# A change to a kernel

A Trainium2 kernel in Tile. Each change is traced through the code before it is run; then its result is given, and at the end why.

## The inputs

From the reference program:

~~~python
D_MODEL = 1024
BATCH = 1
SEQ = 256
DEPTH = 2
N_MIXERS = 2
A_CONFIGS = ((128, 1), (512, 4), (2048, 16))
A_GROUPS = len(A_CONFIGS)
A_HEADS = 16
A_HEAD_DIM = D_MODEL // A_HEADS
A_WIDTH = A_HEADS * A_HEAD_DIM
N_BUCKETS = 32
MAX_DISTANCE = 2048
B_HEADS = 4
B_DK = D_MODEL // 2 // B_HEADS
B_DV = D_MODEL // B_HEADS
B_QK = B_HEADS * B_DK
B_V = B_HEADS * B_DV
B_GATE_RANK = 16
B_TAU = 16.0
B_CHUNK = 64
B_IN = 2 * B_QK + B_V + B_GATE_RANK + B_V
D_FF = 2816
CONV_W = 3
EPS = 1e-6
NEG_INF = -1e30
N_A = (DEPTH + 1) // 2
N_B = DEPTH // 2
kernel_name = "hybrid_dilated_gla_convffn"
_drawn_inputs = setup_inputs
def setup_inputs(seed: int = 0) -> dict:
    key = jax.random.key(seed)
    ks = jax.random.split(key, 24)
    f32 = jnp.float32
    nrm = lambda k, shape, s: jax.random.normal(k, shape, f32) * s
    D = D_MODEL
    return {
        "x": nrm(ks[0], (BATCH, SEQ, D), 1.0),
        "c": nrm(ks[1], (BATCH, D), 1.0),
        "w_in_a": nrm(ks[2], (N_A, D, A_GROUPS * 3 * A_WIDTH), D ** -0.5),
        "w_out_a": nrm(ks[3], (N_A, A_WIDTH, D), A_WIDTH ** -0.5),
        "rel_bias": nrm(ks[4], (N_BUCKETS, A_GROUPS * A_HEADS), 0.5),
        "w_in_b": nrm(ks[5], (N_B, D, B_IN), D ** -0.5),
        "w_gate_b": nrm(ks[6], (N_B, B_GATE_RANK, B_QK), B_GATE_RANK ** -0.5),
        "b_gate_b": nrm(ks[7], (N_B, B_QK), 0.1),
        "gnorm_b": 1.0 + nrm(ks[8], (N_B, B_DV), 0.02),
        "w_out_b": nrm(ks[9], (N_B, B_V, D), B_V ** -0.5),
        "norm_mix": 1.0 + nrm(ks[10], (DEPTH, D), 0.02),
        "norm_ffn": 1.0 + nrm(ks[11], (DEPTH, D), 0.02),
        "w_ada": nrm(ks[12], (DEPTH, D, 6 * D), 0.5 * D ** -0.5),
        "b_ada": nrm(ks[13], (DEPTH, 6 * D), 0.02),
        "w_up": nrm(ks[14], (DEPTH, D, 2 * D_FF), D ** -0.5),
        "conv_w": nrm(ks[15], (DEPTH, CONV_W, 2 * D_FF), CONV_W ** -0.5),
        "conv_b": nrm(ks[16], (DEPTH, 2 * D_FF), 0.02),
        "w_down": nrm(ks[17], (DEPTH, D_FF, D), D_FF ** -0.5),
        "norm_final": 1.0 + nrm(ks[18], (D,), 0.02),
    }
def setup_inputs(seed=0):
    import zlib
    import numpy as np
    out = dict(_drawn_inputs(seed))
    spreads = {}
    factors = {'b_gate_b': 6.001,
     'gnorm_b': 8.0,
     'norm_mix': 6.756,
     'norm_ffn': 6.659,
     'conv_b': 6.834,
     'norm_final': 2.894}
    for name, (base, spread) in spreads.items():
        noise = np.random.default_rng([zlib.crc32(name.encode()), seed]).standard_normal(out[name].shape)
        drawn = base * np.exp(spread * noise) if base else spread * noise
        out[name] = __import__('jax').numpy.asarray(drawn.astype(out[name].dtype))
    for name, factor in factors.items():
        out[name] = (out[name] * factor).astype(out[name].dtype)
    return out
~~~

## The kernel

This version passes the check below.

~~~python
import math
from contextlib import ExitStack, contextmanager
import numpy as np
import concourse.bass as bass
import concourse.tile as tile
from concourse import mybir
from concourse.masks import make_identity
from concourse._compat import with_exitstack
F32 = mybir.dt.float32
EXP_LN = "natural_log_exp_and_others"
F32R = mybir.dt.float32r
U32 = mybir.dt.uint32
AF = mybir.ActivationFunctionType
ALU = mybir.AluOpType
P = 128
D = 1024
T = 256
KT = D // P
E = 64
NPAIR = 8
NG = 3
FF = 2816
NFF = FF // P
NH_B = 4
CH = 64
EPS = 1e-6
NEG = -1e30
CONFIGS = ((128, 1), (512, 4), (2048, 16))
N_BUCKETS = 32
MAX_DISTANCE = 2048
ROWS = ((0, 512), (2, 256), (1, 256))
NROW = 1024
BCOLS = 2 * P + T + 1
C_BADA = 0
C_NMIX = C_BADA + 96
C_NFFN = C_NMIX + 16
C_NFIN = C_NFFN + 16
C_CW = C_NFIN + 8
C_CB = C_CW + 2 * 3 * 44
C_BG = C_CB + 2 * 44
C_GN = C_BG + 4
C_END = C_GN + 2
ADA_ORDER = [x for kt in range(KT) for x in ((0, kt), (1, kt))]
ADA_ORDER += [(2, kt) for kt in range(KT)]
ADA_ORDER += [x for kt in range(KT) for x in ((3, kt), (4, kt))]
ADA_ORDER += [(5, kt) for kt in range(KT)]
@with_exitstack
def trunk(ctx: ExitStack, tc: tile.TileContext, I, out):
    nc = tc.nc
    PSUM = bass.MemoryType.PSUM
    const = ctx.enter_context(tc.tile_pool(name="const", bufs=1))
    state = ctx.enter_context(tc.tile_pool(name="state", bufs=1))
    wraw = ctx.enter_context(tc.tile_pool(name="wraw", bufs=4))
    wspl = ctx.enter_context(tc.tile_pool(name="wspl", bufs=3))
    tmp = ctx.enter_context(tc.tile_pool(name="tmp", bufs=3))
    psum = ctx.enter_context(tc.tile_pool(name="psum", bufs=2, space=PSUM))
    dram = ctx.enter_context(tc.tile_pool(name="dram", bufs=1, space=bass.MemoryType.DRAM))
    cycle = iter("pstpstst" * 1000)
    def bank(name="ps", tag=None):
        tag = tag or next(cycle)
        return psum.tile([P, 512], F32, tag=tag, name=name, bufs={"p": 2, "s": 3, "t": 3}[tag])
    mm = nc.tensor.matmul
    def exp_ln_after(last):
        with tc.issue_after(last.ins):
            nc.scalar.preload_act_table_set(EXP_LN)
    c_row = wspl.tile([P, 2048], F32, tag="whi", name="c_row")
    nc.sync.dma_start(c_row[:1, :D], I["c"])
    x_all = state.tile([P, KT, T], F32, name="x_all")
    x = [x_all[:, kt, :] for kt in range(KT)]
    for i in range(2):
        nc.sync.dma_start(x_all[:, 4 * i : 4 * i + 4, :], I["xT"][:, 4 * i : 4 * i + 4, :])
    small = const.tile([P, C_END], F32, name="small")
    nc.sync.dma_start(small, I["small"])
    def col(at):
        return small[:, at : at + 1]
    ones_row = const.tile([1, P], F32, name="ones_row")
    nc.vector.memset(ones_row, 1.0)
    ones_d = const.tile([P, P], F32, name="ones_d")
    nc.vector.memset(ones_d, 1.0 / D)
    ones_v = const.tile([P, P], F32, name="ones_v")
    nc.vector.memset(ones_v, 1.0 / 256)
    eps = const.tile([P, 1], F32, name="eps")
    nc.vector.memset(eps, EPS)
    ident = const.tile([P, P], F32, name="ident")
    make_identity(nc, ident)
    c_bc = const.tile([P, D], F32, name="c_bc")
    for n in range(2):
        ps = bank("cb", "t")
        mm(ps, ones_row, c_row[:1, 512 * n : 512 * n + 512], start=True, stop=True)
        silu = nc.scalar.activation(c_bc[:, 512 * n : 512 * n + 512], ps, AF.Silu)
    exp_ln_after(silu)
    mod = {}
    def ada_chunk(l, n, engines="vv"):
        raw = wraw.tile([P, 2048], F32, tag="raw", name="ada_raw")
        nc.sync.dma_start(raw, I["w_ada"][l, n])
        for s in range(2):
            piece, kt = ADA_ORDER[2 * n + s]
            dot = tmp.tile([P, 1], F32, tag="dot", name="dot", bufs=4)
            w = raw[:, D * s : D * s + D]
            if engines[s] == "v":
                nc.vector.tensor_tensor_reduce(
                    w, w, c_bc, op0=ALU.mult, op1=ALU.add, scale=1.0, scalar=0.0, accum_out=dot,
                )
            else:
                nc.gpsimd.tensor_tensor(w, w, c_bc, op=ALU.mult)
                nc.scalar.activation(w, w, AF.Identity, accum_out=dot)
            m = state.tile([P, 1], F32, tag=f"mod{l}{piece}{kt}", name="mod")
            b = col(C_BADA + 48 * l + 8 * piece + kt)
            if piece in (1, 4):
                g = col((C_NMIX if piece == 1 else C_NFFN) + 8 * l + kt)
                sc = tmp.tile([P, 1], F32, tag="sc", name="sc", bufs=4)
                nc.vector.tensor_scalar(sc, dot, b, 1.0, op0=ALU.add, op1=ALU.add)
                nc.vector.tensor_tensor(m, sc, g, op=ALU.mult)
            else:
                nc.vector.tensor_tensor(m, dot, b, op=ALU.add)
            mod[l, piece, kt] = m
    last_load = [None]
    def split(src, n, pool=True, dmas=1):
        raw = wraw.tile([P, 2048], F32, tag="raw", name="raw")
        for i in range(dmas):
            c = slice(n * i // dmas, n * (i + 1) // dmas)
            last_load[0] = nc.sync.dma_start(raw[:, c], src[:, c])
        hi = wspl.tile([P, 2048], F32R, tag="whi", name="whi")
        lo = wspl.tile([P, 2048], F32R, tag="wlo", name="wlo")
        for i in range(0, n, n // 2):
            c = slice(i, i + n // 2)
            nc.scalar.copy(hi[:, c], raw[:, c])
        cuts = [0, n // 2, n] if not pool else [0, 3 * n // 8, 3 * n // 4, n]
        for i, (a, b) in enumerate(zip(cuts, cuts[1:])):
            eng = nc.gpsimd if i == 2 else nc.vector
            eng.tensor_tensor(lo[:, a:b], raw[:, a:b], hi[:, a:b].bitcast(F32), op=ALU.subtract)
        return hi, lo
    def mm3(ps, a, b, start, stop):
        mm(ps, a[0], b[0], start=start, stop=False)
        mm(ps, a[0], b[1], start=False, stop=False)
        mm(ps, a[1], b[0], start=False, stop=stop)
    def hpart(name, dt, n=KT):
        return [state.tile([P, T], dt, tag=f"{name}{k}", name=name) for k in range(n)]
    def rstd_of(squares, ones, tag=None):
        ps = bank("ms", tag)
        for i, sq in enumerate(squares):
            mm(ps[:, :T], ones, sq, start=(i == 0), stop=(i == len(squares) - 1))
        ln = tmp.tile([P, T], F32, tag="ln", name="ln", bufs=2)
        nc.scalar.activation(ln, ps[:, :T], AF.Ln, bias=eps[:, 0:1])
        r = tmp.tile([P, T], F32, tag="rstd", name="rstd", bufs=2)
        nc.scalar.activation(r, ln, AF.Exp, scale=-0.5)
        return r
    sums = {}
    def add_square(kt):
        sq = tmp.tile([P, T], F32, tag="sq", name="sq")
        i = nc.scalar.activation(sq, x[kt], AF.Square)
        if kt in (0, KT - 1):
            sums[kt > 0] = sq
        else:
            acc = tmp.tile([P, T], F32, tag="sqacc", name="sqacc")
            (nc.gpsimd if kt < 6 else nc.vector).tensor_tensor(acc, sums[0], sq, op=ALU.add)
            sums[0] = acc
        if kt < 6:
            squared[0] = i
    h_hi, h_lo = hpart("hhi", F32R), hpart("hlo", F32R)
    def by_residue(ap):
        return ap.rearrange("p (i r) -> p r i", r=2)
    def in_order(ap):
        return ap.rearrange("p (r i) -> p i r", r=2)
    def grouped(ap):
        return ap.rearrange("p (r i) -> p r i", r=2)
    chain = {}
    squared = [None, None]
    @contextmanager
    def behind(*those):
        with ExitStack() as st:
            for i in those:
                st.enter_context(tc.issue_after(i.ins))
            yield
    def normed(l, sub, squares=None):
        r = rstd_of(squares or [sums[0], sums[1]], ones_d)
        for kt in range(KT):
            xr = tmp.tile([P, T], F32, tag="xr", name="xr")
            a, sh = mod[l, 3 * sub + 1, kt], mod[l, 3 * sub, kt]
            nc.vector.scalar_tensor_tensor(xr, x[kt], a[:, 0:1], r, op0=ALU.mult, op1=ALU.mult)
            src, hi, lo = xr[:, :], h_hi[kt][:, :], h_lo[kt][:, :]
            if (l, sub) == (0, 0):
                src, hi, lo = by_residue(src), grouped(hi), grouped(lo)
            i = nc.scalar.activation(hi, src, AF.Identity, bias=sh[:, 0:1])
            j = nc.vector.scalar_tensor_tensor(
                lo, src, sh[:, 0:1], hi.bitcast(F32), op0=ALU.add, op1=ALU.subtract
            )
            chain[kt] = i, j
        return [(h_hi[kt], h_lo[kt]) for kt in range(KT)]
    def residual(l, sub, kt, ps):
        g = mod[l, 3 * sub + 2, kt]
        i = nc.vector.scalar_tensor_tensor(x[kt], ps, g[:, 0:1], x[kt], op0=ALU.mult, op1=ALU.add)
        if kt < 6:
            squared[1] = i
    def parts(w, at, n=P):
        return w[0][:, at : at + n], w[1][:, at : at + n]
    tab = const.tile([33, 48], F32, name="tab")
    nc.sync.dma_start(tab[:32, :], I["rel_bias"])
    nc.vector.memset(tab[32:33, :], 1.0)
    oh = wspl.tile([P, 2048], F32, tag="whi", name="oh")
    nc.sync.dma_start(oh[:33, :NROW], I["onehot"])
    rows = wspl.tile([P, 2048], F32, tag="wlo", name="rows")
    rows_d = dram.tile([16, NROW], F32, name="rows_d")
    at_pool = tc.tile_pool(name="att", bufs=2)
    att = at_pool.__enter__()
    def load_bias(u):
        b = att.tile([P, 2, BCOLS], F32, tag="bias", name="bias")
        r = rows_d[:, :]
        for hh in range(2):
            at = r.offset + (2 * u + hh) * NROW
            src = bass.AP(r.tensor, at, [[2, P], [1, T + 1]])
            nc.sync.dma_start(b[:, hh, 2 * P :], src)
            src = bass.AP(r.tensor, at + 512, [[1, P], [256, 2], [1, P]])
            nc.sync.dma_start(b[:, hh, 0 : 2 * P].rearrange("p (g x) -> p g x", g=2), src)
        return b
    sq = att.tile([P, KT, T], F32, tag="bias", name="sq")
    nc.vector.tensor_tensor(sq[:, 0:4, :], x_all[:, 0:4, :], x_all[:, 0:4, :], op=ALU.mult)
    nc.scalar.activation(sq[:, 4:8, :], x_all[:, 4:8, :], AF.Square)
    for n in (4, 2, 1):
        nc.vector.tensor_tensor(sq[:, 0:n, :], sq[:, 0:n, :], sq[:, n : 2 * n, :], op=ALU.add)
    squares = [sq[:, 0, :]]
    at = 0
    for g, n in ROWS:
        ps = bank("rows", "s")
        c = slice(at, at + n)
        mm(ps[:16, :n], tab[:, 16 * g : 16 * g + 16], oh[:33, c], start=True, stop=True)
        nc.scalar.copy(rows[:16, c], ps[:16, :n])
        at += n
    w0 = []
    for kt in range(KT):
        ada_chunk(0, kt)
        w0.append(split(I["w0"][kt], 15 * P, dmas=2))
        if kt == 5:
            with tc.issue_after(last_load[0].ins):
                nc.sync.dma_start(rows_d, rows[:16, :NROW])
    h = normed(0, 0, squares=squares)
    o_hi, o_lo = [], []
    rest = [(0, n) for n in range(8, 24)] + [(1, n) for n in range(24)]
    def next_ada():
        if rest:
            ada_chunk(*rest.pop(0))
    def attend(u, q, k, v, bias):
        p_t = []
        for hh in range(2):
            e = slice(E * hh, E * hh + E)
            p = att.tile([P, 2, 512], F32, tag="prob", name="prob")
            m = tmp.tile([P, 8], F32, tag="m", name="m")
            b = bias[:, hh, :]
            for n in range(2):
                s = bank("s", "s")
                mm(s[:, 0:T], q[0][e, P * n : P * n + P], k[0][e, :], start=True, stop=True)
                for g in (1, 2):
                    c = slice(P * n, P * n + P)
                    mm(s[:, P * g + P : P * g + 2 * P], q[g][e, c], k[g][e, c], start=True, stop=True)
                first = BCOLS - 2 + n
                back = bass.AP(b.tensor, b.offset + first, [b.ap[0], [T - 1 - first, 2], [-1, T]])
                nc.vector.tensor_tensor_reduce(
                    p[:, n, :].rearrange("p (a b) -> p a b", a=2), s.rearrange("p (a b) -> p a b", a=2), back,
                    op0=ALU.add, op1=ALU.max, scale=1.0, scalar=-3e38, accum_out=m[:, n : n + 1],
                )
            nc.vector.tensor_scalar(m[:, 2:4], m[:, 0:2], -1.0, None, op0=ALU.mult)
            for n in range(2):
                nc.scalar.activation(p[:, n, :], p[:, n, :], AF.Exp, bias=m[:, 2 + n : 3 + n],
                                     accum_out=m[:, 4 + n : 5 + n])
            nc.vector.reciprocal(m[:, 6:8], m[:, 4:6])
            dg = att.tile([P, 2, P], F32, tag="dg", name="dg")
            for n in range(2):
                nc.vector.tensor_scalar(dg[:, n, :], ident, m[:, 6 + n : 7 + n], None, op0=ALU.mult)
            pt = att.tile([P, 2, 512], F32, tag="pt", name="pt")
            for n in range(2):
                t = bank("t", "t")
                for j in range(2):
                    keys = by_residue(p[:, j, 0:T])[:, n, :]
                    mm(t[:, P * j : P * j + P], keys, dg[:, j, :], start=True, stop=True)
                for g in (1, 2):
                    mm(t[:, P * g + P : P * g + 2 * P], p[:, n, P * g + P : P * g + 2 * P], dg[:, n, :],
                       start=True, stop=True)
                (nc.vector.tensor_copy if n else nc.scalar.copy)(pt[:, n, :], t)
            p_t.append(pt)
        po = bank("po", "t")
        for n in range(2):
            for hh in range(2):
                mm(po[E * hh : E * hh + E, :T], v[n][:, E * hh : E * hh + E], p_t[hh][:, n, 0:T],
                   start=(n == 0), stop=False)
        for n in range(2):
            for g in (1, 2):
                for hh in range(2):
                    mm(po[E * hh : E * hh + E, P * n : P * n + P],
                       v[n][:, P * g + E * hh : P * g + E * hh + E],
                       p_t[hh][:, n, P * g + P : P * g + 2 * P], start=False, stop=(n == 1 and g == 2))
        hi = att.tile([P, T], F32R, tag=f"ohi{u}", name="ohi", bufs=1)
        lo = att.tile([P, T], F32R, tag=f"olo{u}", name="olo", bufs=1)
        src, hv, lv = in_order(po[:, :T]), *(z.rearrange("p (i r) -> p i r", r=2) for z in (hi, lo))
        nc.scalar.copy(hv, src)
        nc.vector.tensor_tensor(lv, src, hv.bitcast(F32), op=ALU.subtract)
        o_hi.append(hi)
        o_lo.append(lo)
    def evacuate(q, k, g, pq, pk):
        nc.scalar.mul(q[g], pq, 0.125)
        if g == 0:
            nc.vector.tensor_copy(k[g].rearrange("p (i r) -> p i r", r=2), in_order(pk))
        else:
            nc.vector.tensor_copy(k[g], pk)
    for u in range(NPAIR):
        with tc.issue_after(last_load[0].ins):
            bias = load_bias(u)
        q = [att.tile([P, T], F32, tag=f"q{g}", name="q") for g in range(NG)]
        k = [att.tile([P, T], F32, tag=f"k{g}", name="k") for g in range(NG)]
        v = [att.tile([P, NG * P], F32, tag=f"v{t}", name="v") for t in range(2)]
        if u == 0:
            b0 = [bank("pqk", tg) for tg in "ssspp"]
            pqk = [b[:, T * i : T * i + T] for b in b0[:3] for i in range(2)]
            pv = b0[3:]
            b1 = [bank("pqk", "t") for _ in range(3)]
            pqk1 = [b[:, T * i : T * i + T] for b in b1 for i in range(2)]
            for kt in range(KT):
                s, e = kt == 0, kt == KT - 1
                for i in range(2 * NG):
                    mm3(pqk[i][:, :T], parts(w0[kt], P * i), h[kt], s and i % 2 == 0, e and i % 2 == 1)
                wv = parts(w0[kt], 6 * P, NG * P)
                for t in range(2):
                    ht = [y[:, P * t : P * t + P] for y in h[kt]]
                    mm3(pv[t][:, : NG * P], ht, wv, s, e)
                for i in range(2 * NG):
                    mm3(pqk1[i], parts(w0[kt], 9 * P + P * i), h[kt], s and i % 2 == 0, e and i % 2 == 1)
        if u < 2:
            for g in range(NG):
                evacuate(q, k, g, (pqk, pqk1)[u][2 * g], (pqk, pqk1)[u][2 * g + 1])
        else:
            for g in range(NG):
                w = split(I["wqk"][u - 2, g], 2048)
                pqk = bank("pqk", "p")
                pq, pk = pqk[:, :T], pqk[:, T:]
                for kt in range(KT):
                    s, e = kt == 0, kt == KT - 1
                    mm3(pq[:, :T], parts(w, 2 * P * kt), h[kt], s, False)
                    mm3(pk[:, :T], parts(w, 2 * P * kt + P), h[kt], False, e)
                evacuate(q, k, g, pq, pk)
        if u > 0:
            pv = [bank("pv", "p") for _ in range(2)]
            for half in range(2):
                w = split(I["wv"][u - 1, half], 1536)
                for k4 in range(4):
                    kt = 4 * half + k4
                    wv = parts(w, 384 * k4, 384)
                    for t in range(2):
                        ht = [y[:, P * t : P * t + P] for y in h[kt]]
                        mm3(pv[t][:, :384], ht, wv, kt == 0, kt == KT - 1)
        nc.scalar.copy(v[0], pv[0][:, :384])
        nc.vector.tensor_copy(v[1], pv[1][:, :384])
        attend(u, q, k, v, bias)
        if 0 < u < NPAIR - 1:
            for n in range(3):
                next_ada()
    o = list(zip(o_hi, o_lo))
    def project(src, o, l, sub):
        for n in range(4):
            w = split(src[n], 2048)
            ps = [bank("py", "ppst"[n])] * 2
            if n == 3:
                ps[1] = bank("py", "s")
            order = [(kt, i) for kt in range(KT) for i in range(2)]
            if n == 3:
                order.sort(key=lambda x: x[1])
            for kt, i in order:
                mm3(ps[i][:, T * i : T * i + T], parts(w, 2 * P * kt + P * i), o[kt],
                    kt == 0 and (n == 3 or i == 0), kt == KT - 1 and (n == 3 or i == 1))
            for i in range(2):
                residual(l, sub, 2 * n + i, ps[i][:, T * i : T * i + T])
                add_square(2 * n + i)
    project(I["w_out_a"], o, 0, 0)
    at_pool.__exit__(None, None, None)
    def ffn(l):
        h = normed(l, 1)
        with tc.tile_pool(name=f"ffn{l}", bufs=2) as pool:
            g_hi = [pool.tile([P, T], F32R, tag=f"ghi{i}", name="ghi", bufs=1) for i in range(NFF)]
            g_lo = [pool.tile([P, T], F32R, tag=f"glo{i}", name="glo", bufs=1) for i in range(NFF)]
            for i in range(NFF):
                with behind(*((), chain[3], chain[7])[min(i, 2)]):
                    w = split(I["w_up"][l, i], 2048)
                pab = bank("pab")
                pu = [pab[:, :T], pab[:, T:]]
                for kt in range(KT):
                    for s in range(2):
                        mm3(pu[s][:, :T], parts(w, 2 * P * kt + P * s), h[kt], kt == 0 and s == 0, kt == KT - 1 and s == 1)
                ab = []
                for s in range(2):
                    f = i + NFF * s
                    cw = [col(C_CW + 132 * l + 44 * j + f) for j in range(3)]
                    r = pool.tile([P, T], F32, tag=f"r{s}", name="r")
                    u = pu[s]
                    nc.scalar.activation(r, u[:, :T], AF.Identity, scale=cw[2], bias=col(C_CB + 44 * l + f))
                    nc.vector.scalar_tensor_tensor(r[:, 1:T], u[:, 0 : T - 1], cw[1], r[:, 1:T],
                                                   op0=ALU.mult, op1=ALU.add)
                    nc.vector.scalar_tensor_tensor(r[:, 2:T], u[:, 0 : T - 2], cw[0], r[:, 2:T],
                                                   op0=ALU.mult, op1=ALU.add)
                    ab.append(r)
                sa = pool.tile([P, T], F32, tag="sa", name="sa")
                silu = nc.scalar.activation(sa, ab[0], AF.Silu)
                g32 = pool.tile([P, T], F32, tag="g32", name="g32")
                nc.vector.tensor_tensor(g32, sa, ab[1], op=ALU.mult)
                nc.scalar.copy(g_hi[i], g32)
                nc.vector.tensor_tensor(g_lo[i], g32, g_hi[i].bitcast(F32), op=ALU.subtract)
                if i % (3, 5)[l] == 2 and i < 20:
                    with behind(*chain[7]):
                        next_ada()
            exp_ln_after(silu)
            for f2 in range(0, KT, 2):
                pd = [bank("pd") for _ in range(2)]
                for half, f in ((0, 0), (0, 1), (1, 0), (1, 1)):
                    w = split(I["w_down"][l, f2 + f, half], 11 * P)
                    for j in range(11):
                        i = 11 * half + j
                        mm3(pd[f][:, :T], parts(w, P * j), (g_hi[i], g_lo[i]), i == 0, i == NFF - 1)
                for f in range(2):
                    residual(l, 1, f2 + f, pd[f][:, :T])
                    add_square(f2 + f)
                    if l == 0 and f2 < 6:
                        next_ada()
    ffn(0)
    gl_pool = tc.tile_pool(name="gla", bufs=1)
    gla = gl_pool.__enter__()
    def gt(shape, name, dt=F32, bufs=1, tag=None):
        return gla.tile(shape, dt, tag=tag or name, name=name, bufs=bufs)
    nbg = gt([P, NH_B], "nbg")
    nc.vector.tensor_scalar(nbg, small[:, C_BG : C_BG + 4], -1.0, None, op0=ALU.mult)
    keep = gt([P, NH_B * T], "keep", tag="D")
    nc.gpsimd.memset(keep, 1.0)
    nc.gpsimd.memset(keep.rearrange("p (n c) -> p n c", c=CH)[:, :, 0:1], 0.0)
    h = normed(1, 0)
    causal = gt([P, P], "causal")
    nc.sync.dma_start(causal, I["causal"])
    with behind(*squared):
        w_gl = split(I["w_glr"], 7 * 16 + P)
    w_g = gt([16, 512], "w_g")
    nc.sync.dma_start(w_g, I["w_gate"])
    ps = bank("glr")
    for kt in range(KT):
        mm3(ps[:, :T], parts(w_gl, 16 * kt), h[kt], kt == 0, kt == KT - 1)
    glr = gt([16, T], "glr")
    glr_copy = nc.vector.tensor_copy(glr, ps[:16, :T])
    nz = gt([P, NH_B * T], "nz", tag="A")
    for hd in range(NH_B):
        ps = bank("z")
        mm(ps[:, :T], w_g[:, P * hd : P * hd + P], glr, start=True, stop=True)
        nc.scalar.activation(nz[:, T * hd : T * hd + T], ps[:, :T], AF.Identity,
                             scale=-1.0, bias=nbg[:, hd : hd + 1])
    ea = gt([P, NH_B * T], "ea", tag="B")
    nc.scalar.activation(ea, nz, AF.Abs)
    nc.scalar.activation(ea, ea, AF.Exp, scale=-1.0)
    nc.scalar.activation(ea, ea, AF.Ln, bias=1.0)
    sp = gt([P, NH_B * T], "sp", tag="C")
    nc.vector.scalar_tensor_tensor(sp, nz, 0.0, ea, op0=ALU.max, op1=ALU.add)
    cs = gt([P, NH_B * T], "cs")
    nc.vector.tensor_tensor_scan(cs, keep, sp, 0.0, op0=ALU.mult, op1=ALU.add)
    cs3 = cs.rearrange("p (n c) -> p n c", c=CH)
    last = cs3[:, :, CH - 1 : CH]
    e_q, e_k, e_d = (gt([P, NH_B * T], n, tag=t) for n, t in (("e_q", "A"), ("e_k", "B"), ("e_d", "D")))
    nc.scalar.activation(e_q, cs, AF.Exp, scale=-1.0 / 16)
    nc.scalar.activation(e_k, cs, AF.Exp, scale=1.0 / 16)
    dl = gt([P, NH_B * T], "dl", tag="C")
    nc.vector.tensor_tensor(dl.rearrange("p (n c) -> p n c", c=CH), cs3,
                            last.to_broadcast([P, NH_B * 4, CH]), op=ALU.subtract)
    nc.scalar.activation(e_d, dl, AF.Exp, scale=1.0 / 16)
    dec = gt([P, NH_B * 4], "dec")
    nc.scalar.activation(dec, last.rearrange("p n c -> p (n c)"), AF.Exp, scale=-1.0 / 16)
    pv = [[bank("pv", tg) for _ in range(2)] for tg in "ps"]
    for n in range(4):
        with behind(*((chain[7][0], glr_copy) if n else squared)):
            w = split(I["w_v_b"][n], 2048)
            if n:
                next_ada()
        for i in range(2):
            kt = 2 * n + i
            for t in range(2):
                ht = [y[:, P * t : P * t + P] for y in h[kt]]
                for s in range(2):
                    mm3(pv[t][s], ht, parts(w, D * i + 512 * s, 512), kt == 0, kt == KT - 1)
    v = [gt([P, D], f"v{t}") for t in range(2)]
    for t in range(2):
        nc.scalar.copy(v[t][:, 0:512], pv[t][0])
        nc.vector.tensor_copy(v[t][:, 512:D], pv[t][1])
    s_r = []
    for n in range(4):
        w = split(I["w_r_b"][n], 2048)
        pr = bank("pr")
        for kt in range(KT):
            for s in range(2):
                mm3(pr[:, T * s : T * s + T], parts(w, 2 * P * kt + P * s), h[kt],
                    kt == 0 and s == 0, kt == KT - 1 and s == 1)
        r = gt([P, 2, T], f"sr{n}")
        next_ada()
        silu = nc.scalar.activation(r, pr.rearrange("p (a b) -> p a b", a=2), AF.Silu)
        for et in range(2):
            nc.gpsimd.tensor_scalar(r[:, et, :], r[:, et, :], col(C_GN + et), None, op0=ALU.mult)
        s_r.append(r)
    exp_ln_after(silu)
    o = []
    for hd in range(NH_B):
        w = split(I["w_qk_b"][hd], 2048)
        pqk = bank("pqk", "p")
        pq, pk = pqk[:, :T], pqk[:, T:]
        for kt in range(KT):
            mm3(pq, parts(w, 2 * P * kt), h[kt], kt == 0, False)
            mm3(pk, parts(w, 2 * P * kt + P), h[kt], False, kt == KT - 1)
        c = slice(T * hd, T * hd + T)
        q_t, k_t, k_d = (gt([P, T], nm, bufs=2) for nm in ("q_t", "k_t", "k_d"))
        nc.vector.scalar_tensor_tensor(q_t, pq, P ** -0.5, e_q[:, c], op0=ALU.mult, op1=ALU.mult)
        nc.vector.tensor_tensor(k_t, pk, e_k[:, c], op=ALU.mult)
        nc.vector.tensor_tensor(k_d, pk, e_d[:, c], op=ALU.mult)
        a_t = []
        ps = bank("a", "s")
        for t in range(2):
            c = slice(P * t, P * t + P)
            mm(ps[:, c], k_t[:, c], q_t[:, c], start=True, stop=True)
            a = gt([P, P], f"a{t}", bufs=2)
            nc.gpsimd.memset(a, 0.0)
            nc.vector.copy_predicated(a, causal.bitcast(U32), ps[:, c])
            a_t.append(a)
        ps = bank("kdt", "t")
        kd = gt([P, T], "kdT", bufs=2)
        for t in range(2):
            c = slice(P * t, P * t + P)
            nc.tensor.transpose(ps[:, c], k_d[:, c], ident)
        nc.vector.tensor_copy(kd, ps[:, :T])
        vh = slice(T * hd, T * hd + T)
        st = []
        for n in range(3):
            t, r = n // 2, slice(CH * (n % 2), CH * (n % 2) + CH)
            ps = bank("kv", "stt"[n])
            mm(ps[:, :T], kd[r, P * t : P * t + P], v[t][r, vh], start=True, stop=True)
            s = gt([P, T], f"st{n}")
            if n == 0:
                nc.vector.tensor_copy(s, ps[:, :T])
            else:
                nc.vector.scalar_tensor_tensor(s, st[-1], dec[:, 4 * hd + n : 4 * hd + n + 1], ps[:, :T],
                                               op0=ALU.mult, op1=ALU.add)
            st.append(s)
        po = bank("o", "s")
        for et in range(2):
            ev = slice(T * hd + P * et, T * hd + P * et + P)
            for t in range(2):
                d = po[:, T * et + P * t : T * et + P * t + P]
                mm(d, v[t][:, ev], a_t[t], start=True, stop=False)
                for n in range(2 * t, 2 * t + 2):
                    if n:
                        mm(po[:, T * et + CH * n : T * et + CH * n + CH],
                           st[n - 1][:, P * et : P * et + P], q_t[:, CH * n : CH * n + CH],
                           start=False, stop=(n % 2 == 1))
        sq = gt([P, 2 * T], "osq", bufs=2)
        nc.scalar.activation(sq, po, AF.Square)
        acc = gt([P, T], "oacc", bufs=2)
        nc.vector.tensor_tensor(acc, sq[:, 0:T], sq[:, T : 2 * T], op=ALU.add)
        og = gt([P, 2, T], "og", bufs=2)
        nc.vector.tensor_tensor(og, po.rearrange("p (a b) -> p a b", a=2), s_r[hd], op=ALU.mult)
        rr = rstd_of([acc], ones_v, "t")
        for et in range(2):
            i = 2 * hd + et
            on = og[:, et, :]
            nc.vector.tensor_tensor(on, on, rr, op=ALU.mult)
            hi, lo = gt([P, T], f"ohi{i}", F32R), gt([P, T], f"olo{i}", F32R)
            nc.scalar.copy(hi, on)
            nc.vector.tensor_tensor(lo, on, hi.bitcast(F32), op=ALU.subtract)
            o.append((hi, lo))
    project(I["w_out_b"], o, 1, 0)
    gl_pool.__exit__(None, None, None)
    ffn(1)
    with tc.tile_pool(name="fin", bufs=1) as pool:
        y = pool.tile([P, KT, T], F32, name="y")
        xg = pool.tile([P, KT - 1, T], F32, name="xg")
        for kt in range(KT - 1):
            nc.gpsimd.tensor_scalar(xg[:, kt, :], x[kt], col(C_NFIN + kt), None, op0=ALU.mult)
        r = rstd_of([sums[0], sums[1]], ones_d)
        for kt in range(3):
            nc.gpsimd.tensor_tensor(y[:, kt, :], xg[:, kt, :], r, op=ALU.mult)
        for kt in range(3, KT - 1):
            nc.vector.tensor_tensor(y[:, kt, :], xg[:, kt, :], r, op=ALU.mult)
        nc.vector.scalar_tensor_tensor(y[:, 7, :], x[7], col(C_NFIN + 7), r, op0=ALU.mult, op1=ALU.mult)
        for eng, a, b in ((nc.sync, 3, 6), (nc.scalar, 0, 3), (nc.sync, 6, 8)):
            eng.dma_start(out[a:b].rearrange("k p t -> p k t"), y[:, a:b, :])
def _bias_onehot():
    oh = np.zeros((33, NROW), np.float32)
    exact = N_BUCKETS // 2
    at = 0
    for g, size in ROWS:
        window, dilation = CONFIGS[g]
        dist = np.arange(512) - 255 if g == 0 else 2 * (np.arange(256) - 127)
        n = np.maximum(dist, exact).astype(np.float32)
        large = exact + (
            np.log(n / np.float32(exact)) / np.float32(math.log(MAX_DISTANCE / exact)) * np.float32(N_BUCKETS - exact)
        ).astype(np.int32)
        bucket = np.where(dist < exact, dist, np.minimum(large, N_BUCKETS - 1))
        ok = (dist >= 0) & (dist <= window) & (dist % dilation == 0) & (dist < T)
        for j in range(size):
            oh[bucket[j] if ok[j] else 32, at + j] = 1.0 if ok[j] else NEG
        at += size
    return oh
def _laid_out(a):
    A = {}
    def vec(v):
        return v.reshape(-1, P).T
    A["c"] = a["c"]
    A["small"] = np.concatenate(
        [vec(a[n]) for n in ("b_ada", "norm_mix", "norm_ffn", "norm_final", "conv_w", "conv_b", "b_gate_b", "gnorm_b")],
        axis=1,
    )
    A["xT"] = a["x"][0].T.reshape(KT, P, T).transpose(1, 0, 2)
    wa = a["w_ada"].reshape(2, D, 6, KT, P)
    wa = np.stack([wa[:, :, p, k, :] for p, k in ADA_ORDER], axis=1)
    A["w_ada"] = wa.reshape(2, 24, 2, D, P).transpose(0, 1, 4, 2, 3).reshape(2, 24, P, 2 * D)
    A["rel_bias"] = a["rel_bias"]
    A["onehot"] = _bias_onehot()
    w = a["w_in_a"][0].reshape(KT, P, NG, 3, NPAIR, P)
    qk = w[:, :, :, 0:2]
    A["w0"] = np.concatenate(
        [
            qk[:, :, :, :, 0].reshape(KT, P, 6 * P),
            w[:, :, :, 2, 0].reshape(KT, P, 3 * P),
            qk[:, :, :, :, 1].reshape(KT, P, 6 * P),
        ],
        axis=2,
    )
    A["wqk"] = qk[:, :, :, :, 2:].transpose(4, 2, 1, 0, 3, 5).reshape(6, NG, P, 2048)
    A["wv"] = w[:, :, :, 2, 1:].reshape(2, 4, P, NG, 7, P).transpose(4, 0, 2, 1, 3, 5).reshape(7, 2, P, 1536)
    def pairs(w):
        n = w.shape[1] // 256
        return w.reshape(KT, P, n, 256).transpose(2, 1, 0, 3).reshape(n, P, 2048)
    A["w_out_a"] = pairs(a["w_out_a"][0])
    A["w_out_b"] = pairs(a["w_out_b"][0])
    wu = a["w_up"].reshape(2, KT, P, 2, NFF, P)
    A["w_up"] = wu.transpose(0, 4, 2, 1, 3, 5).reshape(2, NFF, P, 2048)
    wd = a["w_down"].reshape(2, 2, 11, P, KT, P)
    A["w_down"] = wd.transpose(0, 4, 1, 3, 2, 5).reshape(2, KT, 2, P, 11 * P)
    wb = a["w_in_b"][0]
    A["w_qk_b"] = wb[:, 0:1024].reshape(KT, P, 2, NH_B, P).transpose(3, 1, 0, 2, 4).reshape(NH_B, P, 2048)
    A["w_v_b"] = wb[:, 1024:2048].reshape(4, 2, P, D).transpose(0, 2, 1, 3).reshape(4, P, 2 * D)
    A["w_glr"] = wb[:, 2048:2064].reshape(KT, P, 16).transpose(1, 0, 2).reshape(P, KT * 16)
    A["w_glr"] = np.pad(A["w_glr"], ((0, 0), (0, P - 16)))
    A["w_r_b"] = pairs(wb[:, 2064:])
    A["w_gate"] = a["w_gate_b"][0]
    s, t = np.arange(P)[:, None], np.arange(P)[None, :]
    A["causal"] = ((s // CH == t // CH) & (s <= t)).astype(np.float32)
    return {k: np.ascontiguousarray(v) for k, v in A.items()}
def build(arrays):
    import concourse.bacc as bacc
    nc = bacc.Bacc("TRN2", target_bir_lowering=False, num_devices=1)
    I = {
        k: nc.dram_tensor(f"in_{k}", v.shape, mybir.dt.from_np(v.dtype), kind="ExternalInput").ap()
        for k, v in arrays.items()
    }
    out = nc.dram_tensor("out_y", (KT, P, T), F32, kind="ExternalOutput").ap()
    with tile.TileContext(nc, schedule_with_timeline_sim=True) as tc:
        trunk(tc, I, out)
    return nc
def kernel(**inputs):
    from concourse.bass_utils import run_bass_kernel_spmd
    arrays = _laid_out({k: np.asarray(v) for k, v in inputs.items()})
    nc = build(arrays)
    r = run_bass_kernel_spmd(nc, [{f"in_{k}": v for k, v in arrays.items()}], core_ids=[0])
    y = r.results[0]["out_y"]
    return np.ascontiguousarray(y.reshape(D, T).T.reshape(1, T, D))
~~~

## The check

Each version is built for the chip and then run in the instruction-level simulator with its race detector on. The run must end, and the outputs must be finite and agree with the reference within bounds. A version can fail by a data race, a semaphore race, a deadlock, NaN or inf, wrong values, a read of memory that it has not written, or a refusal by the build. The simulator fills memory that was never written with NaN and refuses most reads of bytes that still belong to an earlier tile. Tile gives a tile its slot at its first write; tiles of one tag take their slots in the order in which the code first writes them, while other ready work may be reordered; a deadlock over slots is found when the kernel is built.

## Change 1, to the kernel above

~~~diff
--- before.py
+++ after.py
@@ -136,14 +136,15 @@
         mm(ps, a[1], b[0], start=False, stop=stop)
     def hpart(name, dt, n=KT):
         return [state.tile([P, T], dt, tag=f"{name}{k}", name=name) for k in range(n)]
+    norm_ops = []
     def rstd_of(squares, ones, tag=None):
         ps = bank("ms", tag)
         for i, sq in enumerate(squares):
-            mm(ps[:, :T], ones, sq, start=(i == 0), stop=(i == len(squares) - 1))
+            a = mm(ps[:, :T], ones, sq, start=(i == 0), stop=(i == len(squares) - 1))
         ln = tmp.tile([P, T], F32, tag="ln", name="ln", bufs=2)
         nc.scalar.activation(ln, ps[:, :T], AF.Ln, bias=eps[:, 0:1])
         r = tmp.tile([P, T], F32, tag="rstd", name="rstd", bufs=2)
-        nc.scalar.activation(r, ln, AF.Exp, scale=-0.5)
+        norm_ops[:] = a, nc.scalar.activation(r, ln, AF.Exp, scale=-0.5)
         return r
     sums = {}
     def add_square(kt):
@@ -219,21 +220,21 @@
     for n in (4, 2, 1):
         nc.vector.tensor_tensor(sq[:, 0:n, :], sq[:, 0:n, :], sq[:, n : 2 * n, :], op=ALU.add)
     squares = [sq[:, 0, :]]
-    at = 0
-    for g, n in ROWS:
-        ps = bank("rows", "s")
-        c = slice(at, at + n)
-        mm(ps[:16, :n], tab[:, 16 * g : 16 * g + 16], oh[:33, c], start=True, stop=True)
-        nc.scalar.copy(rows[:16, c], ps[:16, :n])
-        at += n
     w0 = []
     for kt in range(KT):
         ada_chunk(0, kt)
-        w0.append(split(I["w0"][kt], 15 * P, dmas=2))
-        if kt == 5:
-            with tc.issue_after(last_load[0].ins):
-                nc.sync.dma_start(rows_d, rows[:16, :NROW])
+        w0.append(split(I["w0"][kt], 15 * P, dmas=1 if kt else 2))
     h = normed(0, 0, squares=squares)
+    with behind(*norm_ops):
+        at = 0
+        for g, n in ROWS:
+            ps = bank("rows", "s")
+            c = slice(at, at + n)
+            mm(ps[:16, :n], tab[:, 16 * g : 16 * g + 16], oh[:33, c], start=True, stop=True)
+            nc.scalar.copy(rows[:16, c], ps[:16, :n])
+            at += n
+    with tc.issue_after(last_load[0].ins):
+        nc.sync.dma_start(rows_d, rows[:16, :NROW])
     o_hi, o_lo = [], []
     rest = [(0, n) for n in range(8, 24)] + [(1, n) for n in range(24)]
     def next_ada():
@@ -415,6 +416,8 @@
                 for f in range(2):
                     residual(l, 1, f2 + f, pd[f][:, :T])
                     add_square(f2 + f)
+                    if l == 1 and f2 + f < KT - 1:
+                        nc.scalar.mul(x[f2 + f], x[f2 + f], col(C_NFIN + f2 + f))
                     if l == 0 and f2 < 6:
                         next_ada()
     ffn(0)
@@ -565,19 +568,14 @@
     project(I["w_out_b"], o, 1, 0)
     gl_pool.__exit__(None, None, None)
     ffn(1)
-    with tc.tile_pool(name="fin", bufs=1) as pool:
-        y = pool.tile([P, KT, T], F32, name="y")
-        xg = pool.tile([P, KT - 1, T], F32, name="xg")
-        for kt in range(KT - 1):
-            nc.gpsimd.tensor_scalar(xg[:, kt, :], x[kt], col(C_NFIN + kt), None, op0=ALU.mult)
-        r = rstd_of([sums[0], sums[1]], ones_d)
-        for kt in range(3):
-            nc.gpsimd.tensor_tensor(y[:, kt, :], xg[:, kt, :], r, op=ALU.mult)
-        for kt in range(3, KT - 1):
-            nc.vector.tensor_tensor(y[:, kt, :], xg[:, kt, :], r, op=ALU.mult)
-        nc.vector.scalar_tensor_tensor(y[:, 7, :], x[7], col(C_NFIN + 7), r, op0=ALU.mult, op1=ALU.mult)
-        for eng, a, b in ((nc.sync, 3, 6), (nc.scalar, 0, 3), (nc.sync, 6, 8)):
-            eng.dma_start(out[a:b].rearrange("k p t -> p k t"), y[:, a:b, :])
+    r = rstd_of([sums[0], sums[1]], ones_d)
+    for kt in range(2):
+        nc.gpsimd.tensor_tensor(x[kt], x[kt], r, op=ALU.mult)
+    for kt in range(2, KT - 1):
+        nc.vector.tensor_tensor(x[kt], x[kt], r, op=ALU.mult)
+    nc.vector.scalar_tensor_tensor(x[7], x[7], col(C_NFIN + 7), r, op0=ALU.mult, op1=ALU.mult)
+    for eng, a, b in ((nc.sync, 2, 5), (nc.scalar, 0, 2), (nc.sync, 5, 8)):
+        eng.dma_start(out[a:b].rearrange("k p t -> p k t"), x_all[:, a:b, :])
 def _bias_onehot():
     oh = np.zeros((33, NROW), np.float32)
     exact = N_BUCKETS // 2
~~~

### Trace

1. The diff, hunk by hunk.
 - `norm_ops` now records the last norm matmul and the Exp of `rstd_of`.
 - The three `ROWS` passes (tab × oh into PSUM tag "s", copied to `rows`) move from before the `w0` loop to after `normed(0, 0)`, under `behind(*norm_ops)`.
 - The `w0` loads use one DMA except for kt 0. The store to `rows_d` moves from kt 5 to after the passes.
 - In `ffn(1)`, `x[0..6]` are scaled in place by `C_NFIN` after `add_square`.
 - The final pool with `y` and `xg` goes; `x` is multiplied by `r` in place and stored from `x_all` as 2:5, 0:2 and 5:8.

2. `norm_ops[:] = a, nc.scalar.activation(...)`. Is `a` bound? Every caller gives at least one square, and the loop binds it. `normed(0, 0, squares=squares)` runs before `behind(*norm_ops)`, so the list holds two entries. `behind` is defined above `normed`. The edges hold the rows matmuls behind the norm matmul on TensorE and the rows copies behind Exp on ScalarE. Those two depend only on `sq`, `ones_d` and `eps`, not on any weight, so these edges close no cycle themselves.

3. PSUM banks at the start. `bank("cb", "t")` is used twice. `rstd_of` calls `bank("ms", None)`, which takes `next(cycle)` = "p". Then come three `bank("rows", "s")`, and tag "s" has 3 buffers, so these fill it. The next "s" tiles are the first three of `b0 = [bank("pqk", tg) for tg in "ssspp"]`. Each needs a rows bank released, and a rows bank is released only after `nc.scalar.copy(rows[:16, c], ps[:16, :n])`, its only reader.

4. Tag "whi", 3 buffers, in order of first write: `c_row`, `oh`, hi0, hi1, ..., hi7. `oh` is still written by its DMA before the loop. Its last reads are now the rows matmuls after the loop.
 - hi0 takes the third slot.
 - hi1 takes `c_row`'s slot, free once the two "cb" matmuls have run.
 - hi2 takes `oh`'s slot. Does that block? The rows matmuls need `tab`, `oh`, three free "s" banks and the norm matmul. All are obtainable without hi2, since the scheduler may move ready work ahead. This slot closes.
 - hi3 needs hi0 released. hi0 is read by the u = 0 matmuls at kt = 0, so those must run first.

5. Tag "wlo", 3 buffers. Before the change the order of first writes was `rows`, lo0, lo1, lo2, ...: the copies to `rows` stood ahead of the loop, and `rows` was released by the store to `rows_d` at kt 5. Now `rows = wspl.tile(... tag="wlo" ...)` is still called early, but nothing writes it there. Its first write is the copy after the loop, so the order becomes lo0, lo1, ..., lo7, `rows`. The `tile()` call reserves no slot.

6. Does `rows` get a slot in time? Slots by hand:
 - lo0, lo1 and lo2 take the three slots.
 - lo3 needs lo0 released. lo0 is read by `mm3(..., parts(w0[kt], P * i), h[kt], ...)` at kt = 0, by the wv group, and by the `pqk1` group.
 - lo4 waits on kt = 1, lo5 on kt = 2, lo6 on kt = 3, lo7 on kt = 4.
 - `rows` comes next in the tag and needs lo5 released, so it waits on kt = 5.
 The first copy into `rows` therefore cannot run until the u = 0 matmuls of kt 0 to 5 have run.

7. Can the u = 0 matmuls run? At kt = 0, i = 0 the target is `pqk[0]`, in the first "s" bank of `b0`. By step 3 that bank still belongs to the first rows tile until its copy to `rows` is done. Could the order within "s" flip, with pqk first? The first write of each rows bank is a rows matmul, placed in the code before the u = 0 loop, and tiles of one tag are first written in code order. So pqk cannot overtake them.

8. Could kt = 0's other groups free lo0 alone? The wv group writes "p" banks and the `pqk1` group "t" banks, so those could proceed as far as their tags allow. But lo0 and hi0 are also read by the six `pqk` products, which go to "s" banks. All readers must finish before the release, so lo0 stays held.

9. The cycle:
 - the copy of the first rows bank waits for a "wlo" slot for `rows`;
 - that waits for lo0 (and more) to be released;
 - that waits for the kt = 0 matmuls into `pqk[0]`;
 - that waits for the first rows bank in "s";
 - that waits for the copy.
 Reordering of ready work does not help, since none of these is ready. Every link is a slot held by an unfinished reader or the first-write order of one tag.

10. The single-DMA loads: `dmas=1` gives c = 0:1920, the whole width; nothing is left unwritten. The `rows_d` store follows in code the copies that write all of 0:1024 (512 + 256 + 256), and precedes every `load_bias` in code, so the DRAM dependency remains tracked. Neither breaks the cycle.

11. The in-place scaling: `add_square(f2 + f)` reads `x[kt]` before `nc.scalar.mul` overwrites it, so `sums` holds squares of unscaled x. The condition `f2 + f < KT - 1` scales 0 to 6, and `x[7]` gets its factor in the last `scalar_tensor_tensor`. No later reader in `ffn(1)` takes x: its `h` was formed earlier. The scale is an SBUF `[P, 1]` operand, legal on ScalarE. Values agree with the old y.

12. The tail: GpSimd multiplies 0 and 1, VectorE 2 to 6 and 7. All operands are in SBUF, since `r` is a `tmp` tile. The stores 2:5, 0:2 and 5:8 cover all eight, each after its writes by tracked dependencies. This part holds.

13. Weighing. The tail and the DMA changes look sound. The moved rows passes make `rows` the ninth tile first written in "wlo" instead of the first, while their three PSUM banks fill "s" ahead of the matmuls that must release "wlo". That cycle holds on every schedule and is met first, while the kernel is built. The forecast is a deadlock over slots.

Verdict before the run: it deadlocks (chance of passing: 5 in 100).

### Result

The version deadlocked.

~~~text
DeadlockException: Deadlock detected!
Tile pqk_365 (needed by I-373, InstMatmult from kernel.py::134) is waiting for a slot of tag 's' of pool 'psum' (bufs=3); all of that tag's slots are held by rows_342, rows_345, rows_348.
Tile whi_213 (needed by I-215, InstTensorCopy from kernel.py::127) is waiting for a slot of tag 'whi' (without tag= or offset=, a tile's tag is its name) of pool 'wspl' (bufs=3); all of that tag's slots are held by whi_150, whi_171, whi_192.
Tile ada_raw_283 (needed by I-284, InstDMACopy from kernel.py::95) is waiting for a slot of tag 'raw' of pool 'wraw' (bufs=4); all of that tag's slots are held by raw_211, raw_232, raw_253, raw_274.
If the tiles on a line above must be live at the same time, raise bufs= for their tag or give some of them another tag.
  line 656, in kernel: nc = build(arrays)
  line 650, in build: with tile.TileContext(nc, schedule_with_timeline_sim=True) as tc:
~~~

## Trying a fix

Step 9 found this cycle: pqk_365 is its "s" link, held by rows_342, rows_345 and rows_348; whi_213 and ada_raw_283 are stalled behind it. The repair takes `rows` off "wlo", giving it the "bias" slot that stays empty beside `sq`.

~~~diff
--- before.py
+++ after.py
@@ -201,5 +201,4 @@
     oh = wspl.tile([P, 2048], F32, tag="whi", name="oh")
     nc.sync.dma_start(oh[:33, :NROW], I["onehot"])
-    rows = wspl.tile([P, 2048], F32, tag="wlo", name="rows")
     rows_d = dram.tile([16, NROW], F32, name="rows_d")
     at_pool = tc.tile_pool(name="att", bufs=2)
@@ -221,4 +220,5 @@
         nc.vector.tensor_tensor(sq[:, 0:n, :], sq[:, 0:n, :], sq[:, n : 2 * n, :], op=ALU.add)
     squares = [sq[:, 0, :]]
+    rows = att.tile([P, NROW], F32, tag="bias", name="rows")
     w0 = []
     for kt in range(KT):
~~~

"bias" has two slots, and only `sq` is written before `rows`, so the copies run without any weight being released and the "s" banks pass to pqk. The first bias tile takes the slot of `sq`, the second waits only for the `rows_d` store. At 4096 bytes per partition, `rows` fits a slot that `sq` already makes 8192, so space does not grow. The remaining risk is a fault in the in-place tail, not yet run. Chance of passing: 88 in 100.

The patched version passed the check.

The pass shows that the patch cures the fault and that `rows` fits its slot; it was not run on a chip. Every bias load reads `rows_d` and waits for that store in any case, so holding a "bias" slot until the store adds no wait to the second. No part of the change is lost, and no run tested a hunk alone.

## Why change 1 failed

The deciding rule, from the stated check and the code, is that a tile takes its slot at its first write, in code order within its tag. In the first kernel the copies into `rows` stood ahead of the `w0` loop, which made `rows` first in "wlo" and let the banks in "s" go before any product of u = 0 needed one.

On a chip. The build stops while the instructions are being ordered, so no program exists and nothing reaches a chip.

The trace in hindsight. The forecast was right. Steps 5 to 9 decided it. The message confirms step 3 and step 7 on "s". It also bears out step 4: the three "whi" slots are all held by `whi` tiles, so `oh` had released its own. It prints no "wlo" line; that link follows from the code, and the repair bears it out. The tiles whi_213 and ada_raw_283 are not merely stalled behind the cycle, as the section on the fix has it: lo3 is computed from the first, the load for lo7 follows the second in "raw", and both lo tiles come before `rows` in "wlo". The counts hold: lo7 needs lo4 and `rows` needs lo5, the copies fill 512 + 256 + 256 = 1024 columns, and the load spans 1920. The patched version keeps the single-DMA loads and the in-place scaling by `C_NFIN` and passes with them, which agrees with steps 10 to 12 in the simulator, though none was tested alone; the failing version itself never ran.

To carry over. When a tile's first write moves behind a loop that allocates the same tag, count its new place in first-write order, and check whether the loop's tiles can be released without the slots that this write must free.
